# A change to a kernel

A Trainium2 kernel in raw Bass. Each change is traced through the code before it is run; then its result is given, and at the end why.

## The inputs

From the reference program:

~~~python
D_MODEL = 2048
BATCH = 1
SEQ = 256
DEPTH = 1
DIFF_V_DIM = 128
DIFF_QK_DIM = 64
DIFF_WIDTH = D_MODEL // 2
DIFF_HEADS = DIFF_WIDTH // DIFF_V_DIM
FOX_HEAD_DIM = 128
FOX_WIDTH = D_MODEL // 2
FOX_HEADS = FOX_WIDTH // FOX_HEAD_DIM
ROPE_THETA = 500000.0
ROPE_DIM = DIFF_QK_DIM // 4
BLOCK_Q = 128
EPS = 1e-6
SPLIT_SIZES = (
    DIFF_HEADS * 2 * DIFF_QK_DIM,
    DIFF_HEADS * 2 * DIFF_QK_DIM,
    DIFF_WIDTH,
    DIFF_WIDTH,
    FOX_WIDTH,
    FOX_WIDTH,
    FOX_WIDTH,
    FOX_WIDTH,
    FOX_HEADS,
    D_MODEL,
    D_MODEL,
)
N_IN = sum(SPLIT_SIZES)
kernel_name = "hybrid_diffattn_fox_gated_block"
_drawn_inputs = setup_inputs
def setup_inputs(seed: int = 0) -> dict:
    key = jax.random.key(seed)
    ks = jax.random.split(key, 14)
    f32 = jnp.float32
    x = jax.random.normal(ks[0], (BATCH, SEQ, D_MODEL), f32)
    g_norm = 1.0 + 0.02 * jax.random.normal(ks[1], (DEPTH, D_MODEL), f32)
    w_in = jax.random.normal(ks[2], (DEPTH, D_MODEL, N_IN), f32) * D_MODEL ** -0.5
    lambda_q1 = 0.1 * jax.random.normal(ks[3], (DEPTH, DIFF_QK_DIM), f32)
    lambda_k1 = 0.1 * jax.random.normal(ks[4], (DEPTH, DIFF_QK_DIM), f32)
    lambda_q2 = 0.1 * jax.random.normal(ks[5], (DEPTH, DIFF_QK_DIM), f32)
    lambda_k2 = 0.1 * jax.random.normal(ks[6], (DEPTH, DIFF_QK_DIM), f32)
    g_subln = 1.0 + 0.02 * jax.random.normal(ks[7], (DEPTH, DIFF_V_DIM), f32)
    b_forget = jax.random.uniform(ks[8], (DEPTH, FOX_HEADS), f32, minval=1.0, maxval=4.0)
    w_proj_a = jax.random.normal(ks[9], (DEPTH, DIFF_WIDTH, D_MODEL), f32) * DIFF_WIDTH ** -0.5
    w_proj_b = jax.random.normal(ks[10], (DEPTH, FOX_WIDTH, D_MODEL), f32) * FOX_WIDTH ** -0.5
    w_out = jax.random.normal(ks[11], (DEPTH, D_MODEL, D_MODEL), f32) * D_MODEL ** -0.5
    g_final = 1.0 + 0.02 * jax.random.normal(ks[12], (D_MODEL,), f32)
    return {"x": x, "g_norm": g_norm, "w_in": w_in,
            "lambda_q1": lambda_q1, "lambda_k1": lambda_k1,
            "lambda_q2": lambda_q2, "lambda_k2": lambda_k2,
            "g_subln": g_subln, "b_forget": b_forget,
            "w_proj_a": w_proj_a, "w_proj_b": w_proj_b, "w_out": w_out,
            "g_final": g_final}
def setup_inputs(seed=0):
    import zlib
    import numpy as np
    out = dict(_drawn_inputs(seed))
    spreads = {}
    factors = {'g_norm': 4.816,
     'lambda_q1': 8.0,
     'lambda_k1': 5.904,
     'lambda_q2': 8.0,
     'lambda_k2': 2.718,
     'g_subln': 8.0,
     'g_final': 2.903}
    for name, (base, spread) in spreads.items():
        noise = np.random.default_rng([zlib.crc32(name.encode()), seed]).standard_normal(out[name].shape)
        drawn = base * np.exp(spread * noise) if base else spread * noise
        out[name] = __import__('jax').numpy.asarray(drawn.astype(out[name].dtype))
    for name, factor in factors.items():
        out[name] = (out[name] * factor).astype(out[name].dtype)
    return out
~~~

## The kernel

This version passes the check below. Parts that the changes do not touch are left out, as marked.

~~~python
import math
import numpy as np
import concourse.bass as bass
from concourse import mybir
from contextlib import ExitStack
P = 128
D_MODEL = 2048
SEQ = 256
M_TILES = SEQ // P
KT = D_MODEL // P
HEADS = 8
HD = 128
QK = 64
WIDTH = 1024
ROPE_HALF = 8
EPS = 1e-6
NEG = -3.0e38
LAM_INIT = 0.8 - 0.6 * math.exp(-0.3 * 0)
CHUNK = 512
RING = 4
TILES = 8
SPLIT_AHEAD = 4
DIFF_COL = 0
FOX_COL = 4 * WIDTH
FL_COL = 8 * WIDTH
MERGE_COL = FL_COL + HEADS
Q_OFF, K_OFF, V_OFF, G_OFF = 0, WIDTH, 2 * WIDTH, 3 * WIDTH
C_ZERO, C_MASK, C_TRI, C_COS, C_SIN, C_SEL, C_ALL = 0, P, 2 * P, 3 * P, 3 * P + 16, 3 * P + 32, 3 * P + 40
def build(nc, x, g_norm, w_in, lq1, lk1, lq2, lk2, g_subln, b_forget, w_a, w_b, w_out, g_final,
# ... lines 30 to 32 left out
    ALU = mybir.AluOpType
    ACT = mybir.ActivationFunctionType
    AX = mybir.AxisListType
    ds = bass.ds
# ... lines 37 to 42 left out
    c_rows_dram = nc.dram_tensor("c_rows_dram", [HEADS, SEQ], fp32, kind="Internal").ap()
    ctx = ExitStack()
    with ctx:
        def sb(name, shape, dt=fp32):
            return ctx.enter_context(nc.sbuf_tensor(name, shape, dt))
        def bank(name):
            return ctx.enter_context(nc.psum_tensor(name, [P, 512], fp32))
        def sem(name):
            return ctx.enter_context(nc.semaphore(name))
# ... lines 52 to 54 left out
        hT_hi = sb("hT_hi", [P, KT, SEQ], fp32r)
        hT_lo = sb("hT_lo", [P, KT, SEQ], fp32r)
        fox_z = sb("fox_z", [P, M_TILES, 4 * WIDTH])
        diff_z = sb("diff_z", [P, M_TILES, 4 * WIDTH])
# ... lines 59 to 76 left out
        c_nat = sb("c_nat", [P, M_TILES, HEADS])
        c_neg = sb("c_neg", [HEADS, SEQ])
        qkv_nat = sb("qkv_nat", [P, M_TILES, 3, HD])
        qkT_hi = sb("qkT_hi", [P, 2, SEQ], fp32r)
        qkT_lo = sb("qkT_lo", [P, 2, SEQ], fp32r)
        v_hi = sb("v_hi", [P, M_TILES, HD], fp32r)
        v_lo = sb("v_lo", [P, M_TILES, HD], fp32r)
        bias = sb("bias", [P, 3 * P])
        probs = sb("probs", [P, 2, 3 * P])
        wait_slot = sb("wait_slot", [P, 1])
        row_max = sb("row_max", [P, 4])
        neg_max = sb("neg_max", [P, 4])
        sums = sb("sums", [P, 4])
        inv = sb("inv", [P, 4])
        pT_hi = sb("pT_hi", [P, 3 * P], fp32r)
        pT_lo = sb("pT_lo", [P, 3 * P], fp32r)
        gate_tanh = sb("gate_tanh", [P, M_TILES, HD])
        gate = sb("gate", [P, M_TILES, HD])
        og = sb("og", [P, M_TILES, HD])
        o_ssq = sb("o_ssq", [P, M_TILES])
        o_ms = sb("o_ms", [P, M_TILES])
        o_rstd = sb("o_rstd", [P, M_TILES])
# ... lines 99 to 106 left out
        ones = early[:, 4 * P:5 * P]
        gn_rows = early[0:KT, 5 * P:6 * P]
        flT = early[0:2 * HEADS, 6 * P:6 * P + SEQ]
        wfl_parts = qkT_hi[:].rearrange("p i n -> p (i n)")[:, 0:KT * 2 * HEADS + P - 2 * HEADS]
        wfl_v = wfl_parts[:, 0:KT * 2 * HEADS].rearrange("p (k c) -> p k c", c=2 * HEADS)
        mask = consts[:, C_MASK:C_MASK + P]
        zero_mask = consts[:, C_ZERO:C_ZERO + 2 * P]
# ... lines 114 to 124 left out
        Z = [bank(f"Z{i}") for i in range(4)]
        A, B, C, Dk = bank("A"), bank("B"), bank("C"), bank("Dk")
        T_BANKS = [A, B, C, Dk]
        SMALL = 16 * 7
        raw_loaded = [sem(f"raw_loaded{i}") for i in range(RING)]
        hi_ready, lo_ready, w_used = sem("hi_ready"), sem("lo_ready"), sem("w_used")
# ... lines 131 to 138 left out
        wfl_hi_ready, wfl_ready = sem("wfl_hi_ready"), sem("wfl_ready")
        flT_done, flT_ready = sem("flT_done"), sem("flT_ready")
# ... lines 141 to 144 left out
        act_step, dve_step, pool_step = sem("act_step"), sem("dve_step"), sem("pool_step")
        scale_ready, tanh_ready = sem("scale_ready"), sem("tanh_ready")
        qkv_ready, bias_ready = sem("qkv_ready"), sem("bias_ready")
        v_hi_ready, v_ready = sem("v_hi_ready"), sem("v_ready")
        qkT_done, qkT_hi_ready, qkT_ready = sem("qkT_done"), sem("qkT_hi_ready"), sem("qkT_ready")
        scores_done, max_ready, exp_done, probs_ready = sem("scores_done"), sem("max_ready"), sem("exp_done"), sem("probs_ready")
        pT_done, pT_hi_ready, pT_ready, o_done = sem("pT_done"), sem("pT_hi_ready"), sem("pT_ready"), sem("o_done")
        o_ms_ready = sem("o_ms_ready")
        o_squared, o_rstd_ready, og_ready = sem("o_squared"), sem("o_rstd_ready"), sem("og_ready")
        oT_done, oT_hi_ready, oT_lo_ready = sem("oT_done"), sem("oT_hi_ready"), sem("oT_lo_ready")
# ... lines 155 to 163 left out
            def load(c, j, src):
                if not (isinstance(c, int) and 8 * c + j < RING):
                    sp.wait_ge(lo_ready, 8 * c + (j - RING + 1))
                sp.dma_start(w_raw[:, j % RING], src).then_inc(raw_loaded[j % RING], 16)
# ... lines 168 to 195 left out
        def _(pe):
            def split_product(acc, a_hi, a_lo, b_hi, b_lo, first, last):
                pe.matmul(acc, a_hi, b_hi, start=first, stop=False)
                pe.matmul(acc, a_hi, b_lo, start=False, stop=False)
                return pe.matmul(acc, a_lo, b_hi, start=False, stop=last)
            def tile(c, j, pair, stat_hi, stat_lo, k0, first, last):
                pe.wait_ge(hi_ready, 8 * c + (j + 1))
                pe.wait_ge(lo_ready, 8 * c + (j + 1))
                for kk in range(2):
                    for m in range(M_TILES):
                        tok = slice(m * P, (m + 1) * P)
                        mm = split_product(Z[2 * pair + m][:], stat_hi[:, k0 + kk, tok], stat_lo[:, k0 + kk, tok],
                                           w_hi[:, j % RING, kk], w_lo[:, j % RING, kk], first and kk == 0, last and kk == 1)
                mm.then_inc(w_used, 1)
            def banks_free(fill):
                pe.wait_ge(evac[0], fill - 1)
                pe.wait_ge(evac[1], fill - 1)
            def z_tile(c, j, pair):
                tile(c, j, pair, hT_hi, hT_lo, 2 * j, j == 0, j == TILES - 1)
            def x_transposes(j):
                pe.wait_ge(x_loaded[j], 16)
                if j == 3:
                    pe.wait_ge(g_col_ready, 1)
                if j >= 4:
                    pe.wait_ge(xl_ready, j - 3)
                for kk in range(2):
                    for m in range(M_TILES):
                        k = 2 * j + kk
                        mm = pe.transpose(T_BANKS[j % 4][:, (2 * kk + m) * P:(2 * kk + m + 1) * P],
                                          x_sb[:, m, k * P:(k + 1) * P], ident[:])
                mm.then_inc(xT_done, 1)
            def head_transposes(g):
                pe.wait_ge(qkv_ready, g + 1)
                for i in range(2):
                    for m in range(M_TILES):
                        mm = pe.transpose(A[:, (2 * i + m) * P:(2 * i + m + 1) * P], qkv_nat[:, m, i, :], ident[:])
                mm.then_inc(qkT_done, 1)
            def scores(g, maps):
                pe.wait_ge(qkT_ready, g + 1)
                for i in range(maps):
                    part = slice(0, P) if maps == 1 else slice(i * QK, (i + 1) * QK)
                    for q, keys, cols in ((slice(0, P), slice(0, P), slice(0, P)),
                                          (slice(P, 2 * P), slice(0, 2 * P), slice(P, 3 * P))):
                        mm = split_product((B, C)[i][:, cols], qkT_hi[part, 0, q], qkT_lo[part, 0, q],
                                           qkT_hi[part, 1, keys], qkT_lo[part, 1, keys], True, True)
                mm.then_inc(scores_done, 1)
            def prob_transposes(ready, count):
                pe.wait_ge(ready, count)
                for b in range(3):
                    mm = pe.transpose(Dk[:, b * P:(b + 1) * P], probs[:, 0, b * P:(b + 1) * P], ident[:])
                mm.then_inc(pT_done, 1)
            def values(g):
                pe.wait_ge(v_ready, g + 1)
                pe.wait_ge(pT_ready, g + 1)
                for b, (q, k) in enumerate(((0, 0), (1, 0), (1, 1))):
                    cols = slice(b * P, (b + 1) * P)
                    mm = split_product(A[:, q * P:(q + 1) * P], pT_hi[:, cols], pT_lo[:, cols],
                                       v_hi[:, k, :], v_lo[:, k, :], b < 2, b != 1)
                mm.then_inc(o_done, 1)
            def gated_transposes(g):
                pe.wait_ge(og_ready, g + 1)
                for m in range(M_TILES):
                    mm = pe.transpose(Dk[:, m * P:(m + 1) * P], og[:, m, :], ident[:])
                mm.then_inc(oT_done, 1)
            def merged_transposes(n):
                pe.wait_ge(m_ready, n + 1)
                for i in range(4):
                    for m in range(M_TILES):
                        mm = pe.transpose((A, B)[i // 2][:, (2 * (i % 2) + m) * P:(2 * (i % 2) + m + 1) * P],
                                          m_a[:, m, i * P:(i + 1) * P], ident[:])
                mm.then_inc(mT_done, 1)
            pe.wait_ge(ident_ready, 2)
            pe.wait_ge(gn_loaded, 16)
            pe.matmul(Dk[:, 0:KT], gn_rows, ident[0:KT, 0:KT], start=True, stop=True).then_inc(gT_done, 1)
            x_transposes(0)
            x_transposes(1)
# ... lines 272 to 274 left out
                z_tile(0, j, 0)
                if j + 2 < TILES:
                    x_transposes(j + 2)
            pe.wait_ge(wfl_ready, 3)
            for k in range(KT):
                for n, part in enumerate((hT_hi, hT_lo)):
                    mm = pe.matmul(A[:, 0:SEQ], wfl_parts[:, 2 * HEADS * k:2 * HEADS * k + P], part[:, k, :],
                                   start=(k == 0 and n == 0), stop=(k == KT - 1 and n == 1))
            mm.then_inc(flT_done, 1)
            for j in range(TILES):
                z_tile(1, j, 1)
                if j == 0:
                    pe.wait_ge(flT_ready, 1)
                    pe.wait_ge(small_loaded, SMALL)
                    for m in range(M_TILES):
                        mm = pe.matmul(B[:, m * HEADS:(m + 1) * HEADS], flT[:, m * P:(m + 1) * P], sum_parts, start=True, stop=True)
                    mm.then_inc(fl_done, 1)
                if j == 2:
                    pe.wait_ge(log_f_ready, 1)
                    pe.wait_ge(pool_const, 2)
                    pe.matmul(B[:, 0:HEADS], tri, log_f[:, 0, :], start=True, stop=True)
                    pe.matmul(B[:, HEADS:2 * HEADS], ones, log_f[:, 0, :], start=True, stop=False)
                    pe.matmul(B[:, HEADS:2 * HEADS], tri, log_f[:, 1, :], start=False, stop=True).then_inc(c_done, 1)
                if j == 4:
                    pe.wait_ge(c_nat_ready, 1)
                    for m in range(M_TILES):
                        mm = pe.matmul(C[0:HEADS, m * P:(m + 1) * P], c_nat[:, m, :], ident[:], start=True, stop=True)
                    mm.then_inc(cT_done, 1)
            with pe.Fori(1, 4) as i:
                for half in range(2):
# ... lines 305 to 340 left out
            def projection(n):
                for j in range(TILES):
                    if j % 4 == 0:
                        banks_free(2 * n + (24 + j // 4))
                    if j < 4 and isinstance(n, int):
                        pe.wait_ge(oT_lo_ready, HEADS + 2 * j + 2)
                    tile(n + 24, j, j // 4, oT_hi, oT_lo, (HEADS if j < 4 else 0) + 2 * (j % 4), j % 4 == 0, j % 4 == 3)
                    if j == 1 and not isinstance(n, int):
                        merged_transposes(n - 1)
# ... lines 350 to 375 left out
        def _(act):
            def split(c, j):
                act.wait_ge(w_used, 8 * c + (j + 1))
                act.wait_ge(raw_loaded[j % RING], 32 * c + (16 * (2 + (j >= 4))))
                act.activation(w_hi[:, j % RING], w_raw[:, j % RING], ACT.Copy).then_inc(hi_ready, 1)
            def evacuate(c, half, z, col):
                act.wait_ge(w_used, 8 * c + 8)
                act.activation(z[:, 0, ds(col, CHUNK)], Z[2 * half][:], ACT.Copy, scale=rstd[:, 0:1]).then_inc(evac[0], 1)
            def x_part(j):
                act.wait_ge(xT_done, j + 1)
                for kk in range(2):
                    k = 2 * j + kk
                    ins = act.activation(hT_hi[:, k, :], T_BANKS[j % 4][:, kk * SEQ:(kk + 1) * SEQ], ACT.Copy,
                                         scale=g_col[:, k:k + 1])
                ins.then_inc(xh_ready, 1)
# ... lines 391 to 396 left out
            for j in range(TILES):
                if j < 4:
                    x_part(j + 4)
                if j in (4, 5):
                    m = j - 4
                    act.activation(square_out[:, m, :], x_sb[:, m, :], ACT.Square, accum_out=ssq[:, m:m + 1]).then_inc(x_squared, 1)
                if j == 6:
                    act.wait_ge(wfl_loaded, 16)
                    act.activation(wfl_v[:, :, 0:HEADS], wfl, ACT.Copy).then_inc(wfl_hi_ready, 1)
                split(0, j)
            act.wait_ge(rstd_ready, 1)
            evacuate(0, 0, fox_z, 0)
            for j in range(TILES):
                if j == 0:
                    act.wait_ge(fl_ready, 1)
                    act.activation(fl_abs[:], fl[:], ACT.Abs).then_inc(act_step, 1)
                    act.wait_ge(act_step, 1)
                    act.activation(fl_abs[:], fl_abs[:], ACT.Exp, scale=-1.0).then_inc(act_step, 1)
                    act.wait_ge(act_step, 2)
                    act.activation(fl_abs[:], fl_abs[:], ACT.Ln, bias=1.0).then_inc(softplus_ready, 1)
# ... lines 417 to 424 left out
                    for j in range(TILES):
                        split(c, j)
                    evacuate(c, half, fox_z, c * CHUNK)
            def qkT_hi_part(g, q_scale):
                act.wait_ge(qkT_done, g + 1)
                if q_scale is None:
                    act.activation(qkT_hi[:].rearrange("p i n -> p (i n)"), A[:], ACT.Copy).then_inc(qkT_hi_ready, 1)
                else:
                    act.activation(qkT_hi[:, 0, :], A[:, 0:SEQ], ACT.Copy, scale=q_scale)
                    act.activation(qkT_hi[:, 1, :], A[:, SEQ:2 * SEQ], ACT.Copy).then_inc(qkT_hi_ready, 1)
            def pT_hi_part(g):
                act.wait_ge(pT_done, g + 1)
                act.activation(pT_hi[:], Dk[:, 0:3 * P], ACT.Copy).then_inc(pT_hi_ready, 1)
            def tanh(z, h, n):
                act.wait_ge(evac[0], n)
                act.wait_ge(evac[1], n)
                act.activation(gate_tanh[:], z[:, :, ds(h * HD + G_OFF, HD)], ACT.Tanh, scale=0.5).then_inc(tanh_ready, 1)
            def exps(g, maps, scale):
                act.wait_ge(max_ready, g + 1)
                for i in range(maps):
                    act.activation(probs[:, i, 0:P], probs[:, i, 0:P], ACT.Exp, bias=neg_max[:, 2 * i:2 * i + 1],
                                   scale=scale, accum_out=sums[:, 2 * i:2 * i + 1])
                    ins = act.activation(probs[:, i, P:3 * P], probs[:, i, P:3 * P], ACT.Exp,
                                         bias=neg_max[:, 2 * i + 1:2 * i + 2], scale=scale,
                                         accum_out=sums[:, 2 * i + 1:2 * i + 2])
                ins.then_inc(exp_done, 1)
            def gated_hi(g, branch):
                act.wait_ge(oT_done, g + 1)
                act.activation(oT_hi[:, ds(g, 1), :], Dk[:, 0:SEQ].rearrange("p (a n) -> p a n", a=1), ACT.Copy,
                               scale=o_scale[:, branch:branch + 1]).then_inc(oT_hi_ready, 1)
            act.wait_ge(scale_ready, 2)
            with act.Fori(4, 8) as i:
                for half in range(2):
                    c = 2 * i + half
                    for j in range(TILES):
                        if j == 0:
                            qkT_hi_part(c - 8, HD ** -0.5)
                        if j == 4:
                            pT_hi_part(c - 8)
                        if j == 7:
                            gated_hi(c - 8, 0)
                        split(c, j)
# ... lines 467 to 471 left out
            with act.Fori(8, 12) as i:
                for half in range(2):
                    c = 2 * i + half
                    for j in range(TILES):
                        if j == 0:
                            qkT_hi_part(c - 8, None)
                        if j == 4:
                            pT_hi_part(c - 8)
                        if j == 5:
                            act.wait_ge(o_done, c - 7)
                            for m in range(M_TILES):
                                ins = act.activation(gate_tanh[:, m, :], A[:, m * P:(m + 1) * P], ACT.Square,
                                                     accum_out=o_ssq[:, m:m + 1])
                            ins.then_inc(o_squared, 1)
                        if j == 7:
                            gated_hi(c - 8, 1)
# ... lines 488 to 493 left out
            def merged_hi(n):
                act.wait_ge(mT_done, n + 1)
                for b in range(2):
                    act.activation(hT_hi[:, ds(4 * n + 2 * b, 2), :], (A, B)[b][:].rearrange("p (a n) -> p a n", a=2),
                                   ACT.Copy, scale=0.5).then_inc(mT_hi_ready, 1)
            def projection(n):
                for j in range(TILES):
                    if j < 2:
                        z = fox_z[:, :, ds(n * CHUNK + j * D_MODEL, CHUNK)]
                        act.activation(z, z, ACT.Tanh, scale=0.5).then_inc(merge_tanh, 1)
                    if j == 2 and not isinstance(n, int):
                        merged_hi(n - 1)
                    split(n + 24, j)
# ... lines 507 to 511 left out
            def square(m, n):
                act.wait_ge(evac[m], 33 + n)
                act.activation(fox_z[:, 1, m * D_MODEL + n * CHUNK:m * D_MODEL + (n + 1) * CHUNK], y_sb[:, m, n * CHUNK:(n + 1) * CHUNK],
                               ACT.Square, accum_out=y_ssq[:, m, n:n + 1]).then_inc(y_squared, 1)
# ... lines 516 to 538 left out
        def _(dve):
            step = [0]
            def chained(ins):
                step[0] += 1
                ins.then_inc(dve_step, 1)
                dve.wait_ge(dve_step, step[0])
            def split(c, j):
                dve.wait_ge(hi_ready, 8 * c + (j + 5))
                dve.tensor_tensor(w_lo[:, j % RING], w_raw[:, j % RING], w_hi[:, j % RING].bitcast(fp32),
                                  ALU.subtract).then_inc(lo_ready, 1)
            def evacuate(c, half, z, col):
                dve.wait_ge(w_used, 8 * c + 8)
                dve.tensor_scalar(z[:, 1, ds(col, CHUNK)], Z[2 * half + 1][:], rstd[:, 1:2], None,
                                  ALU.mult).then_inc(evac[1], 1)
            def x_part(j):
                dve.wait_ge(xh_ready, j + 1)
                for kk in range(2):
                    k = 2 * j + kk
                    ins = dve.scalar_tensor_tensor(hT_lo[:, k, :], T_BANKS[j % 4][:, kk * SEQ:(kk + 1) * SEQ],
                                                   g_col[:, k:k + 1], hT_hi[:, k, :].bitcast(fp32), ALU.mult, ALU.subtract)
                ins.then_inc(xl_ready, 1)
# ... lines 560 to 580 left out
            for j in range(TILES):
# ... lines 582 to 596 left out
                if j == 4:
                    dve.wait_ge(cT_done, 1)
                    dve.tensor_scalar(c_neg[:], C[0:HEADS, 0:SEQ], -1.0, None, ALU.mult).then_inc(c_neg_ready, 1)
                if j == 5:
                    for i in range(2):
                        dve.tensor_tensor_reduce(lam_tmp[:, i], lam_in[:, 2 * i, :], lam_in[:, 2 * i + 1, :], 1.0, 0.0,
                                                 ALU.mult, ALU.add, lam_dot[:, i:i + 1]).then_inc(lam_dots, 1)
                if j == 7:
                    dve.wait_ge(lam_exps, 1)
                    chained(dve.tensor_tensor(neg_lam[:], lam_exp[:, 1:2], lam_exp[:, 0:1], ALU.subtract))
                    dve.tensor_scalar(neg_lam[:], neg_lam[:], -LAM_INIT, None, ALU.add).then_inc(lam_ready, 1)
                    dve.tensor_scalar(o_scale[:, 1:2], o_scale[:, 1:2], 0.5 * (1.0 - LAM_INIT), None, ALU.mult).then_inc(scale_ready, 1)
                split(1, j)
            evacuate(1, 1, fox_z, CHUNK)
# ... lines 611 to 616 left out
            def masked_max(S, i, add0, add1):
                if i == 0:
                    dve.memset(wait_slot[:], 0.0)
                dve.tensor_tensor_reduce(probs[:, i, 0:P], S[:, 0:P], add0, 1.0, NEG, ALU.add, ALU.max,
                                         row_max[:, 2 * i:2 * i + 1]).then_inc(dve_step, 1)
                dve.tensor_tensor_reduce(probs[:, i, P:3 * P], S[:, P:3 * P], add1, 1.0, NEG, ALU.add, ALU.max,
                                         row_max[:, 2 * i + 1:2 * i + 2]).then_inc(dve_step, 1)
            def qkT_lo_part(g, q_scale):
                dve.wait_ge(qkT_hi_ready, g + 1)
                if q_scale is None:
                    dve.tensor_tensor(qkT_lo[:].rearrange("p i n -> p (i n)"), A[:],
                                      qkT_hi[:].rearrange("p i n -> p (i n)").bitcast(fp32), ALU.subtract).then_inc(qkT_ready, 1)
                else:
                    dve.scalar_tensor_tensor(qkT_lo[:, 0, :], A[:, 0:SEQ], q_scale, qkT_hi[:, 0, :].bitcast(fp32),
                                             ALU.mult, ALU.subtract)
                    dve.tensor_tensor(qkT_lo[:, 1, :], A[:, SEQ:2 * SEQ], qkT_hi[:, 1, :].bitcast(fp32),
                                      ALU.subtract).then_inc(qkT_ready, 1)
            def pT_lo_part(g):
                dve.wait_ge(pT_hi_ready, g + 1)
                dve.tensor_tensor(pT_lo[:], Dk[:, 0:3 * P], pT_hi[:].bitcast(fp32), ALU.subtract).then_inc(pT_ready, 1)
            def gate_product(z, h, g):
                dve.wait_ge(tanh_ready, g + 1)
                dve.scalar_tensor_tensor(gate[:], gate_tanh[:], 1.0, z[:, :, ds(h * HD + G_OFF, HD)],
                                         ALU.add, ALU.mult).then_inc(dve_step, 1)
            def gated_lo(g, branch):
                dve.wait_ge(oT_hi_ready, g + 1)
                dve.scalar_tensor_tensor(oT_lo[:, ds(g, 1), :], Dk[:, 0:SEQ].rearrange("p (a n) -> p a n", a=1),
                                         o_scale[:, branch:branch + 1], oT_hi[:, ds(g, 1), :].bitcast(fp32),
                                         ALU.mult, ALU.subtract).then_inc(oT_lo_ready, 1)
            s0 = step[0]
            with dve.Fori(4, 8) as i:
                for half in range(2):
                    c = 2 * i + half
                    steps = 3 * c + (s0 - 24)
                    for j in range(TILES):
                        if j == 0:
                            qkT_lo_part(c - 8, HD ** -0.5)
                        if j == 1:
                            dve.wait_ge(scores_done, c - 7)
                            dve.wait_ge(bias_ready, 2 * c - 14)
                            masked_max(B, 0, bias[:, 0:P], bias[:, P:3 * P])
                            dve.wait_ge(dve_step, steps + 2)
                            dve.tensor_scalar(neg_max[:, 0:2], row_max[:, 0:2], -1.0, None, ALU.mult).then_inc(max_ready, 1)
                        if j == 3:
                            dve.wait_ge(exp_done, c - 7)
                            dve.reciprocal(inv[:, 0:2], sums[:, 0:2])
                            gate_product(fox_z, c - 8, c - 8)
                        if j == 4:
                            pT_lo_part(c - 8)
                        if j == 5:
                            dve.wait_ge(o_done, c - 7)
                            dve.wait_ge(dve_step, steps + 3)
                            for m in range(M_TILES):
                                ins = dve.scalar_tensor_tensor(og[:, m, :], A[:, m * P:(m + 1) * P], inv[:, m:m + 1],
                                                               gate[:, m, :], ALU.mult, ALU.mult)
                            ins.then_inc(og_ready, 1)
                        if j == 7:
                            gated_lo(c - 8, 0)
# ... lines 675 to 677 left out
            with dve.Fori(8, 12) as i:
                for half in range(2):
                    c = 2 * i + half
                    steps = 9 * c + (s1 - 144)
                    for j in range(TILES):
                        if j == 0:
                            qkT_lo_part(c - 8, None)
                        if j == 1:
                            dve.wait_ge(scores_done, c - 7)
                            for mp, S in enumerate((B, C)):
                                masked_max(S, mp, mask, zero_mask)
                            dve.wait_ge(dve_step, steps + 4)
                            dve.tensor_scalar(neg_max[:], row_max[:], -(QK ** -0.5), None, ALU.mult).then_inc(max_ready, 1)
                        if j == 2:
                            dve.wait_ge(exp_done, c - 7)
                            dve.reciprocal(inv[:], sums[:]).then_inc(dve_step, 1)
                            dve.wait_ge(dve_step, steps + 5)
                            dve.tensor_scalar(inv[:, 2:4], inv[:, 2:4], neg_lam[:, 0:1], None, ALU.mult).then_inc(dve_step, 1)
                            dve.wait_ge(dve_step, steps + 6)
                            for m, sl in enumerate((slice(0, P), slice(P, 3 * P))):
                                dve.tensor_scalar(probs[:, 1, sl], probs[:, 1, sl], inv[:, 2 + m:3 + m], None,
                                                  ALU.mult).then_inc(dve_step, 1)
                            dve.wait_ge(dve_step, steps + 8)
                            for m, sl in enumerate((slice(0, P), slice(P, 3 * P))):
                                ins = dve.scalar_tensor_tensor(probs[:, 0, sl], probs[:, 0, sl], inv[:, m:m + 1],
                                                               probs[:, 1, sl], ALU.mult, ALU.add)
                            ins.then_inc(probs_ready, 1)
                        if j == 3:
                            gate_product(diff_z, c - 16, c - 8)
                        if j == 4:
                            pT_lo_part(c - 8)
                        if j == 5:
                            dve.wait_ge(o_squared, c - 15)
                            dve.tensor_scalar(o_ms[:], o_ssq[:], 1.0 / HD, EPS, ALU.mult, ALU.add).then_inc(o_ms_ready, 1)
                        if j == 6:
                            dve.wait_ge(o_rstd_ready, c - 15)
                            dve.wait_ge(dve_step, steps + 9)
                            for m in range(M_TILES):
                                ins = dve.scalar_tensor_tensor(og[:, m, :], A[:, m * P:(m + 1) * P], o_rstd[:, m:m + 1],
                                                               gate[:, m, :], ALU.mult, ALU.mult)
                            ins.then_inc(og_ready, 1)
                        if j == 7:
                            gated_lo(c - 8, 1)
                        split(c, j)
                    evacuate(c, half, fox_z, c * CHUNK - 16 * CHUNK)
            def merged_lo(n):
                for b in range(2):
                    dve.wait_ge(mT_hi_ready, 2 * n + (b + 1))
                    dve.scalar_tensor_tensor(hT_lo[:, ds(4 * n + 2 * b, 2), :], (A, B)[b][:].rearrange("p (a n) -> p a n", a=2),
                                             0.5, hT_hi[:, ds(4 * n + 2 * b, 2), :].bitcast(fp32),
                                             ALU.mult, ALU.subtract).then_inc(mT_lo_ready, 1)
            def gate_branch(n, branch, dst):
                dve.wait_ge(w_used, 8 * n + (8 * 24 + 4 + 4 * branch))
                dve.wait_ge(merge_tanh, 2 * n + (1 + branch))
                for m in range(M_TILES):
                    dve.scalar_tensor_tensor(dst[:, m, :], fox_z[:, m, ds(n * CHUNK + branch * D_MODEL, CHUNK)], 1.0,
                                             Z[2 * branch + m][:], ALU.add, ALU.mult).then_inc(evac[m], 1)
            def projection(n):
                for j in range(TILES):
                    if j == 2 and not isinstance(n, int):
                        merged_lo(n - 1)
                    split(n + 24, j)
                    if j == 3:
                        gate_branch(n, 0, m_a)
                gate_branch(n, 1, m_b)
                dve.wait_ge(evac[1], 2 * n + 26)
                dve.tensor_tensor(m_a, m_a, m_b, ALU.add).then_inc(m_ready, 1)
# ... lines 745 to 748 left out
            def residual(m, n):
                sl = slice(n * CHUNK, (n + 1) * CHUNK)
                dve.tensor_tensor(y_sb[:, m, sl], Z[2 * (n % 2) + m][:], x_sb[:, m, sl], ALU.add).then_inc(evac[m], 1)
# ... lines 752 to 771 left out
            for m in range(M_TILES):
# ... lines 773 to 781 left out
                dve.scalar_tensor_tensor(yg[:, m, 3 * CHUNK:], y_sb[:, m, 3 * CHUNK:], rstd[:, m:m + 1], rows[:, 3 * CHUNK:],
                                         ALU.mult, ALU.mult).then_inc(out_ready[1], 1)
        @block.gpsimd
        def _(pool):
            step = [0]
            def chained(ins):
                step[0] += 1
                ins.then_inc(pool_step, 1)
                pool.wait_ge(pool_step, step[0])
            pool.memset(ident[:], 0.0).then_inc(ident_ready, 1)
# ... lines 792 to 807 left out
            pool.wait_ge(c_stored, 16)
            pool.dma_start(rows[:], c_rows_dram.rearrange("(a h) n -> a (h n)", a=1).to_broadcast([P, HEADS * SEQ])).then_inc(rows_loaded, 16)
            def past(c):
                pool.wait_ge(w_used, 8 * c - 2)
            def head_copy(z, h, g=None):
                if g is not None:
                    pool.wait_ge(v_ready, g)
                src = z[:, :, 0:3 * WIDTH].rearrange("p m (i n) -> p m i n", i=3)[:, :, :, ds(h * HD, HD)]
                pool.tensor_copy(qkv_nat[:], src).then_inc(qkv_ready, 1)
            def head_v(z, h, g, c=None):
                if c is not None:
                    pool.wait_ge(w_used, 8 * c - 1)
                pool.tensor_copy(v_hi[:], z[:, :, ds(h * HD + V_OFF, HD)]).then_inc(v_hi_ready, 1)
                pool.wait_ge(qkv_ready, g + 1)
                pool.wait_ge(v_hi_ready, g + 1)
                pool.tensor_tensor(v_lo[:], qkv_nat[:, :, 2, :], v_hi[:].bitcast(fp32), ALU.subtract).then_inc(v_ready, 1)
            def head_bias(h, steps):
                for m, sl in enumerate((slice(0, P), slice(P, 3 * P))):
                    n = (m + 1) * P
                    pool.tensor_tensor(bias[:, sl], rows[:].rearrange("p (h n) -> p h n", h=HEADS)[:, ds(h, 1), 0:n],
                                       c_nat[:, m, ds(h, 1)].unsqueeze(2).to_broadcast([P, 1, n]),
                                       ALU.add).then_inc(pool_step, 1)
                pool.wait_ge(pool_step, steps)
                for sl in (slice(0, P), slice(2 * P, 3 * P)):
                    pool.tensor_tensor(bias[:, sl], bias[:, sl], mask, ALU.add).then_inc(bias_ready, 1)
            def evacuated(n):
                pool.wait_ge(evac[0], n)
                pool.wait_ge(evac[1], n)
            evacuated(6)
            pool.wait_ge(rows_loaded, 16)
            pool.wait_ge(c_nat_ready, 1)
            head_copy(fox_z, 0)
            head_bias(0, step[0] + 2)
            head_v(fox_z, 0, 0)
            with pool.Fori(9, 16) as c:
                past(c)
                head_copy(fox_z, c - 8, c - 8)
                head_bias(c - 8, 2 * c + (step[0] + 2 - 16))
                head_v(fox_z, c - 8, c - 8, c)
            step[0] += 2 * HEADS
            evacuated(12)
            for m in range(M_TILES):
# ... lines 850 to 857 left out
                chained(pool.tensor_tensor(x2, rope_t[:, 2], rope_t[:, 3], ALU.add))
            evacuated(14)
            past(16)
            head_copy(diff_z, 0, 8)
            head_v(diff_z, 0, 8, 16)
            def head_rstd(c):
                pool.wait_ge(o_ms_ready, c - 15)
                pool.tensor_tensor(o_rstd[:], o_ms[:], neg_half[:], ALU.pow).then_inc(o_rstd_ready, 1)
            with pool.Fori(16, 23) as c:
                head_rstd(c)
                past(c + 1)
                head_copy(diff_z, c - 15, c - 7)
                head_v(diff_z, c - 15, c - 7, c + 1)
            head_rstd(23)
            pool.wait_ge(gf_loaded, 16)
            for n in range(3):
                sl = slice(n * CHUNK, (n + 1) * CHUNK)
                for m in range(M_TILES):
                    pool.wait_ge(evac[m], 33 + n)
                    pool.tensor_tensor(yg[:, m, sl], y_sb[:, m, sl], rows[:, sl], ALU.mult).then_inc(yg_ready, 1)
            for m in range(M_TILES):
                pool.wait_ge(y_ms_ready, 3 + m)
                pool.tensor_tensor(rstd[:, m:m + 1], ms[:, m:m + 1], neg_half[:, m:m + 1], ALU.pow).then_inc(y_rstd_ready, 1)
def kernel(x, g_norm, w_in, lambda_q1, lambda_k1, lambda_q2, lambda_k2, g_subln, b_forget,
# ... lines 882 to 891 left out
    consts[0:2 * HEADS, C_SEL:C_SEL + HEADS] = np.tile(np.eye(HEADS), (2, 1))
# ... lines 893 to 899 left out
    for name, value in named.items():
        a = np.ascontiguousarray(value)
        arrays[f"in_{name}"] = a
        args.append(nc.dram_tensor(f"in_{name}", a.shape, mybir.dt.from_np(a.dtype), kind="ExternalInput").ap())
    args.append(nc.dram_tensor("out_y", (1, SEQ, D_MODEL), mybir.dt.float32, kind="ExternalOutput").ap())
# ... lines 905 to 908 left out
~~~

## The check

Each version is built for the chip and then run in the instruction-level simulator with its race detector on. The run must end, and the outputs must be finite and agree with the reference within bounds. A version can fail by a data race, a semaphore race, a deadlock, NaN or inf, wrong values, a read of memory that it has not written, or a refusal by the build. The simulator fills memory that was never written with NaN and refuses most reads of bytes that still belong to an earlier tile.

## Change 1, to the kernel above

~~~diff
--- before.py
+++ after.py
@@ -77,10 +77,7 @@
         c_nat = sb("c_nat", [P, M_TILES, HEADS])
         c_neg = sb("c_neg", [HEADS, SEQ])
         qkv_nat = sb("qkv_nat", [P, M_TILES, 3, HD])
-        qkT_hi = sb("qkT_hi", [P, 2, SEQ], fp32r)
-        qkT_lo = sb("qkT_lo", [P, 2, SEQ], fp32r)
-        v_hi = sb("v_hi", [P, M_TILES, HD], fp32r)
-        v_lo = sb("v_lo", [P, M_TILES, HD], fp32r)
+        qkT = sb("qkT", [P, 2, SEQ])
         bias = sb("bias", [P, 3 * P])
         probs = sb("probs", [P, 2, 3 * P])
         wait_slot = sb("wait_slot", [P, 1])
@@ -88,8 +85,8 @@
         neg_max = sb("neg_max", [P, 4])
         sums = sb("sums", [P, 4])
         inv = sb("inv", [P, 4])
-        pT_hi = sb("pT_hi", [P, 3 * P], fp32r)
-        pT_lo = sb("pT_lo", [P, 3 * P], fp32r)
+        pT = sb("pT", [P, 3 * P])
+        wfl_parts = sb("wfl_parts", [P, KT * 2 * HEADS + P - 2 * HEADS], fp32r)
         gate_tanh = sb("gate_tanh", [P, M_TILES, HD])
         gate = sb("gate", [P, M_TILES, HD])
         og = sb("og", [P, M_TILES, HD])
@@ -107,7 +104,6 @@
         ones = early[:, 4 * P:5 * P]
         gn_rows = early[0:KT, 5 * P:6 * P]
         flT = early[0:2 * HEADS, 6 * P:6 * P + SEQ]
-        wfl_parts = qkT_hi[:].rearrange("p i n -> p (i n)")[:, 0:KT * 2 * HEADS + P - 2 * HEADS]
         wfl_v = wfl_parts[:, 0:KT * 2 * HEADS].rearrange("p (k c) -> p k c", c=2 * HEADS)
         mask = consts[:, C_MASK:C_MASK + P]
         zero_mask = consts[:, C_ZERO:C_ZERO + 2 * P]
@@ -145,10 +141,9 @@
         act_step, dve_step, pool_step = sem("act_step"), sem("dve_step"), sem("pool_step")
         scale_ready, tanh_ready = sem("scale_ready"), sem("tanh_ready")
         qkv_ready, bias_ready = sem("qkv_ready"), sem("bias_ready")
-        v_hi_ready, v_ready = sem("v_hi_ready"), sem("v_ready")
-        qkT_done, qkT_hi_ready, qkT_ready = sem("qkT_done"), sem("qkT_hi_ready"), sem("qkT_ready")
+        qkT_done, qT_ready, kT_ready = sem("qkT_done"), sem("qT_ready"), sem("kT_ready")
         scores_done, max_ready, exp_done, probs_ready = sem("scores_done"), sem("max_ready"), sem("exp_done"), sem("probs_ready")
-        pT_done, pT_hi_ready, pT_ready, o_done = sem("pT_done"), sem("pT_hi_ready"), sem("pT_ready"), sem("o_done")
+        pT_done, pT_ready, o_done = sem("pT_done"), sem("pT_ready"), sem("o_done")
         o_ms_ready = sem("o_ms_ready")
         o_squared, o_rstd_ready, og_ready = sem("o_squared"), sem("o_rstd_ready"), sem("og_ready")
         oT_done, oT_hi_ready, oT_lo_ready = sem("oT_done"), sem("oT_hi_ready"), sem("oT_lo_ready")
@@ -231,13 +226,13 @@
                         mm = pe.transpose(A[:, (2 * i + m) * P:(2 * i + m + 1) * P], qkv_nat[:, m, i, :], ident[:])
                 mm.then_inc(qkT_done, 1)
             def scores(g, maps):
-                pe.wait_ge(qkT_ready, g + 1)
+                pe.wait_ge(qT_ready, g + 1)
+                pe.wait_ge(kT_ready, g + 1)
                 for i in range(maps):
                     part = slice(0, P) if maps == 1 else slice(i * QK, (i + 1) * QK)
                     for q, keys, cols in ((slice(0, P), slice(0, P), slice(0, P)),
                                           (slice(P, 2 * P), slice(0, 2 * P), slice(P, 3 * P))):
-                        mm = split_product((B, C)[i][:, cols], qkT_hi[part, 0, q], qkT_lo[part, 0, q],
-                                           qkT_hi[part, 1, keys], qkT_lo[part, 1, keys], True, True)
+                        mm = pe.matmul((B, C)[i][:, cols], qkT[part, 0, q], qkT[part, 1, keys], start=True, stop=True)
                 mm.then_inc(scores_done, 1)
             def prob_transposes(ready, count):
                 pe.wait_ge(ready, count)
@@ -245,12 +240,10 @@
                     mm = pe.transpose(Dk[:, b * P:(b + 1) * P], probs[:, 0, b * P:(b + 1) * P], ident[:])
                 mm.then_inc(pT_done, 1)
             def values(g):
-                pe.wait_ge(v_ready, g + 1)
                 pe.wait_ge(pT_ready, g + 1)
                 for b, (q, k) in enumerate(((0, 0), (1, 0), (1, 1))):
-                    cols = slice(b * P, (b + 1) * P)
-                    mm = split_product(A[:, q * P:(q + 1) * P], pT_hi[:, cols], pT_lo[:, cols],
-                                       v_hi[:, k, :], v_lo[:, k, :], b < 2, b != 1)
+                    mm = pe.matmul(A[:, q * P:(q + 1) * P], pT[:, b * P:(b + 1) * P], qkv_nat[:, k, 2, :],
+                                   start=b < 2, stop=b != 1)
                 mm.then_inc(o_done, 1)
             def gated_transposes(g):
                 pe.wait_ge(og_ready, g + 1)
@@ -275,27 +268,28 @@
                 z_tile(0, j, 0)
                 if j + 2 < TILES:
                     x_transposes(j + 2)
-            pe.wait_ge(wfl_ready, 3)
-            for k in range(KT):
-                for n, part in enumerate((hT_hi, hT_lo)):
-                    mm = pe.matmul(A[:, 0:SEQ], wfl_parts[:, 2 * HEADS * k:2 * HEADS * k + P], part[:, k, :],
-                                   start=(k == 0 and n == 0), stop=(k == KT - 1 and n == 1))
-            mm.then_inc(flT_done, 1)
             for j in range(TILES):
                 z_tile(1, j, 1)
                 if j == 0:
+                    pe.wait_ge(wfl_ready, 3)
+                    for k in range(KT):
+                        for n, part in enumerate((hT_hi, hT_lo)):
+                            mm = pe.matmul(A[:, 0:SEQ], wfl_parts[:, 2 * HEADS * k:2 * HEADS * k + P], part[:, k, :],
+                                           start=(k == 0 and n == 0), stop=(k == KT - 1 and n == 1))
+                    mm.then_inc(flT_done, 1)
+                if j == 1:
                     pe.wait_ge(flT_ready, 1)
                     pe.wait_ge(small_loaded, SMALL)
                     for m in range(M_TILES):
                         mm = pe.matmul(B[:, m * HEADS:(m + 1) * HEADS], flT[:, m * P:(m + 1) * P], sum_parts, start=True, stop=True)
                     mm.then_inc(fl_done, 1)
-                if j == 2:
+                if j == 3:
                     pe.wait_ge(log_f_ready, 1)
                     pe.wait_ge(pool_const, 2)
                     pe.matmul(B[:, 0:HEADS], tri, log_f[:, 0, :], start=True, stop=True)
                     pe.matmul(B[:, HEADS:2 * HEADS], ones, log_f[:, 0, :], start=True, stop=False)
                     pe.matmul(B[:, HEADS:2 * HEADS], tri, log_f[:, 1, :], start=False, stop=True).then_inc(c_done, 1)
-                if j == 4:
+                if j == 5:
                     pe.wait_ge(c_nat_ready, 1)
                     for m in range(M_TILES):
                         mm = pe.matmul(C[0:HEADS, m * P:(m + 1) * P], c_nat[:, m, :], ident[:], start=True, stop=True)
@@ -425,16 +419,12 @@
                     for j in range(TILES):
                         split(c, j)
                     evacuate(c, half, fox_z, c * CHUNK)
-            def qkT_hi_part(g, q_scale):
+            def head_qT(g, q_scale):
                 act.wait_ge(qkT_done, g + 1)
-                if q_scale is None:
-                    act.activation(qkT_hi[:].rearrange("p i n -> p (i n)"), A[:], ACT.Copy).then_inc(qkT_hi_ready, 1)
-                else:
-                    act.activation(qkT_hi[:, 0, :], A[:, 0:SEQ], ACT.Copy, scale=q_scale)
-                    act.activation(qkT_hi[:, 1, :], A[:, SEQ:2 * SEQ], ACT.Copy).then_inc(qkT_hi_ready, 1)
-            def pT_hi_part(g):
+                act.activation(qkT[:, 0, :], A[:, 0:SEQ], ACT.Copy, scale=q_scale).then_inc(qT_ready, 1)
+            def head_pT(g):
                 act.wait_ge(pT_done, g + 1)
-                act.activation(pT_hi[:], Dk[:, 0:3 * P], ACT.Copy).then_inc(pT_hi_ready, 1)
+                act.activation(pT[:], Dk[:, 0:3 * P], ACT.Copy).then_inc(pT_ready, 1)
             def tanh(z, h, n):
                 act.wait_ge(evac[0], n)
                 act.wait_ge(evac[1], n)
@@ -458,9 +448,9 @@
                     c = 2 * i + half
                     for j in range(TILES):
                         if j == 0:
-                            qkT_hi_part(c - 8, HD ** -0.5)
+                            head_qT(c - 8, HD ** -0.5)
                         if j == 4:
-                            pT_hi_part(c - 8)
+                            head_pT(c - 8)
                         if j == 7:
                             gated_hi(c - 8, 0)
                         split(c, j)
@@ -474,9 +464,9 @@
                     c = 2 * i + half
                     for j in range(TILES):
                         if j == 0:
-                            qkT_hi_part(c - 8, None)
+                            head_qT(c - 8, 1.0)
                         if j == 4:
-                            pT_hi_part(c - 8)
+                            head_pT(c - 8)
                         if j == 5:
                             act.wait_ge(o_done, c - 7)
                             for m in range(M_TILES):
@@ -621,19 +611,9 @@
                                          row_max[:, 2 * i:2 * i + 1]).then_inc(dve_step, 1)
                 dve.tensor_tensor_reduce(probs[:, i, P:3 * P], S[:, P:3 * P], add1, 1.0, NEG, ALU.add, ALU.max,
                                          row_max[:, 2 * i + 1:2 * i + 2]).then_inc(dve_step, 1)
-            def qkT_lo_part(g, q_scale):
-                dve.wait_ge(qkT_hi_ready, g + 1)
-                if q_scale is None:
-                    dve.tensor_tensor(qkT_lo[:].rearrange("p i n -> p (i n)"), A[:],
-                                      qkT_hi[:].rearrange("p i n -> p (i n)").bitcast(fp32), ALU.subtract).then_inc(qkT_ready, 1)
-                else:
-                    dve.scalar_tensor_tensor(qkT_lo[:, 0, :], A[:, 0:SEQ], q_scale, qkT_hi[:, 0, :].bitcast(fp32),
-                                             ALU.mult, ALU.subtract)
-                    dve.tensor_tensor(qkT_lo[:, 1, :], A[:, SEQ:2 * SEQ], qkT_hi[:, 1, :].bitcast(fp32),
-                                      ALU.subtract).then_inc(qkT_ready, 1)
-            def pT_lo_part(g):
-                dve.wait_ge(pT_hi_ready, g + 1)
-                dve.tensor_tensor(pT_lo[:], Dk[:, 0:3 * P], pT_hi[:].bitcast(fp32), ALU.subtract).then_inc(pT_ready, 1)
+            def head_kT(g):
+                dve.wait_ge(qkT_done, g + 1)
+                dve.tensor_copy(qkT[:, 1, :], A[:, SEQ:2 * SEQ]).then_inc(kT_ready, 1)
             def gate_product(z, h, g):
                 dve.wait_ge(tanh_ready, g + 1)
                 dve.scalar_tensor_tensor(gate[:], gate_tanh[:], 1.0, z[:, :, ds(h * HD + G_OFF, HD)],
@@ -650,7 +630,7 @@
                     steps = 3 * c + (s0 - 24)
                     for j in range(TILES):
                         if j == 0:
-                            qkT_lo_part(c - 8, HD ** -0.5)
+                            head_kT(c - 8)
                         if j == 1:
                             dve.wait_ge(scores_done, c - 7)
                             dve.wait_ge(bias_ready, 2 * c - 14)
@@ -661,8 +641,6 @@
                             dve.wait_ge(exp_done, c - 7)
                             dve.reciprocal(inv[:, 0:2], sums[:, 0:2])
                             gate_product(fox_z, c - 8, c - 8)
-                        if j == 4:
-                            pT_lo_part(c - 8)
                         if j == 5:
                             dve.wait_ge(o_done, c - 7)
                             dve.wait_ge(dve_step, steps + 3)
@@ -681,7 +659,7 @@
                     steps = 9 * c + (s1 - 144)
                     for j in range(TILES):
                         if j == 0:
-                            qkT_lo_part(c - 8, None)
+                            head_kT(c - 8)
                         if j == 1:
                             dve.wait_ge(scores_done, c - 7)
                             for mp, S in enumerate((B, C)):
@@ -704,8 +682,6 @@
                             ins.then_inc(probs_ready, 1)
                         if j == 3:
                             gate_product(diff_z, c - 16, c - 8)
-                        if j == 4:
-                            pT_lo_part(c - 8)
                         if j == 5:
                             dve.wait_ge(o_squared, c - 15)
                             dve.tensor_scalar(o_ms[:], o_ssq[:], 1.0 / HD, EPS, ALU.mult, ALU.add).then_inc(o_ms_ready, 1)
@@ -808,19 +784,10 @@
             pool.wait_ge(c_stored, 16)
             pool.dma_start(rows[:], c_rows_dram.rearrange("(a h) n -> a (h n)", a=1).to_broadcast([P, HEADS * SEQ])).then_inc(rows_loaded, 16)
             def past(c):
-                pool.wait_ge(w_used, 8 * c - 2)
-            def head_copy(z, h, g=None):
-                if g is not None:
-                    pool.wait_ge(v_ready, g)
+                pool.wait_ge(w_used, 8 * c - 1)
+            def head_copy(z, h):
                 src = z[:, :, 0:3 * WIDTH].rearrange("p m (i n) -> p m i n", i=3)[:, :, :, ds(h * HD, HD)]
                 pool.tensor_copy(qkv_nat[:], src).then_inc(qkv_ready, 1)
-            def head_v(z, h, g, c=None):
-                if c is not None:
-                    pool.wait_ge(w_used, 8 * c - 1)
-                pool.tensor_copy(v_hi[:], z[:, :, ds(h * HD + V_OFF, HD)]).then_inc(v_hi_ready, 1)
-                pool.wait_ge(qkv_ready, g + 1)
-                pool.wait_ge(v_hi_ready, g + 1)
-                pool.tensor_tensor(v_lo[:], qkv_nat[:, :, 2, :], v_hi[:].bitcast(fp32), ALU.subtract).then_inc(v_ready, 1)
             def head_bias(h, steps):
                 for m, sl in enumerate((slice(0, P), slice(P, 3 * P))):
                     n = (m + 1) * P
@@ -838,12 +805,10 @@
             pool.wait_ge(c_nat_ready, 1)
             head_copy(fox_z, 0)
             head_bias(0, step[0] + 2)
-            head_v(fox_z, 0, 0)
             with pool.Fori(9, 16) as c:
                 past(c)
-                head_copy(fox_z, c - 8, c - 8)
+                head_copy(fox_z, c - 8)
                 head_bias(c - 8, 2 * c + (step[0] + 2 - 16))
-                head_v(fox_z, c - 8, c - 8, c)
             step[0] += 2 * HEADS
             evacuated(12)
             for m in range(M_TILES):
@@ -858,16 +823,14 @@
                 chained(pool.tensor_tensor(x2, rope_t[:, 2], rope_t[:, 3], ALU.add))
             evacuated(14)
             past(16)
-            head_copy(diff_z, 0, 8)
-            head_v(diff_z, 0, 8, 16)
+            head_copy(diff_z, 0)
             def head_rstd(c):
                 pool.wait_ge(o_ms_ready, c - 15)
                 pool.tensor_tensor(o_rstd[:], o_ms[:], neg_half[:], ALU.pow).then_inc(o_rstd_ready, 1)
             with pool.Fori(16, 23) as c:
                 head_rstd(c)
                 past(c + 1)
-                head_copy(diff_z, c - 15, c - 7)
-                head_v(diff_z, c - 15, c - 7, c + 1)
+                head_copy(diff_z, c - 15)
             head_rstd(23)
             pool.wait_ge(gf_loaded, 16)
             for n in range(3):
~~~

### Trace

1. Hunks in order.
 - SBUF: `qkT_hi`, `qkT_lo`, `v_hi`, `v_lo`, `pT_hi`, `pT_lo` go. fp32 `qkT` [P,2,256] and `pT` [P,384] come, and fp32r `wfl_parts` [P,368] gets its own bytes.
 - Semaphores: `v_hi_ready`, `v_ready`, `qkT_hi_ready`, `qkT_ready`, `pT_hi_ready` go. `qT_ready` and `kT_ready` come. `pT_ready` stays.
 - PE: `scores` waits on both new semaphores and runs one fp32 matmul per block. `values` reads `pT` and `qkv_nat[:, k, 2, :]`.
 - PE, chunk 1: the forget-gate matmuls (banks A, B, C) each move one tile later.
 - ACT: `head_qT` copies A[:, 0:256]. `head_pT` copies Dk and increments `pT_ready`.
 - DVE: `head_kT` copies A[:, 256:512]. `pT_lo_part` at j == 4 goes from both loops.
 - Pool: `head_v` goes, `past(c)` waits for `8 * c - 1` instead of `8 * c - 2`, and `head_copy` loses its `v_ready` wait.

2. Space and names. Per partition, 2048+2048+1024+1024+1536+1536 = 9216 bytes leave and 2048+1536+1472 = 5056 arrive, so the total shrinks. `wfl_parts` is 16·16+128−16 = 368 wide, and k = 15 reads columns 240..367. `wfl_v` covers 0..255. The writer of 256..367 is in left-out lines; `wfl_ready` reaching 3 stands for it. The name is unchanged, so a writer that uses it still lands in these bytes.

3. Operands. `qkT[64:128, ...]` starts both operands at partition 64, as before. The moving operand is at most 256 columns. fp32 SBUF inputs with fp32 output in PSUM are legal. In `values`, b=0 is a finished group on A[:, 0:128]. b=1 starts A[:, 128:256] and clears the bank's bits, and b=2 adds to the columns b=1 wrote. The sum is right.

4. Can the moved chunk-1 matmuls deadlock? ACT's `split(0, 7)` makes `hi_ready` 12 and DVE's makes `lo_ready` 12. ACT waits `fl_ready` before `split(1, 0)`. PE gives `fl_done` after `z_tile(1, 1)`, which needs counts of 10. `c_done` follows `z_tile(1, 3)`, which needs 12. Both are met without any `split(1, ...)`. `cT_done` follows `z_tile(1, 5)`, which needs 14. DVE waits for it at j == 4 after `split(1, 3)`, when `lo_ready` can be 16. The compute engines close no cycle. Where Pool stores c is left out.

5. Is `qkv_nat` overwritten while `values` reads it? Pool for c=9 waits `w_used` ≥ 71, which is chunk 8, tile 6. The former `v_hi` write used that same `8 * c - 1`, so `values(0)` is ahead of that tile on PE. Matmuls complete in program order, so the overwrite comes after. For c=16 the count is 127, and for c=23 the copy of the last head uses `past(23)` = 183 (loop value 22). The first read of v is covered by `pe.wait_ge(qkv_ready, g + 1)` in `head_transposes`, earlier on PE.

6. `qkT` and `pT` reuse. Writes for head g+1 follow `qkT_done` or `pT_done` of g+1, which PE reaches after `scores(g)` or `values(g)`. Bank A is rewritten by `values(g)` only after `scores(g)` waited on both `qT_ready` and `kT_ready`. Those hazards are ordered.

7. Does anything separate the two reads of bank A? `head_qT` is `act.wait_ge(qkT_done, g + 1)` then a read of A[:, 0:SEQ]. `head_kT` is `dve.wait_ge(qkT_done, g + 1)` then a read of A[:, SEQ:2 * SEQ]. One increment releases both, and neither waits on the other. Previously DVE waited on `qkT_hi_ready`, after ACT's read. The two halves are 1024 bytes each of one 2 KiB bank, on all four quadrants. The Trainium skill's PSUM page says two engines on one bank and quadrant collide even when both read, at disjoint columns. This happens at every head, g=0 included. Whether the simulator reports read against read cannot be told from the printed lines.

8. `pT_ready` formerly came from DVE; which waits leaned on that? In the diff loop DVE ran `gate_product` at j == 3 and then `pT_lo_part` at j == 4. So `pT_ready` → `values` → `o_done` used to imply that `gate_product` had read `gate_tanh`. Now `head_pT` on ACT increments `pT_ready`.

9. ACT at j == 5 in that loop runs `act.wait_ge(o_done, c - 7)` and then writes `gate_tanh[:, m, :]` with Square. DVE's `gate_product(diff_z, c - 16, c - 8)` reads `gate_tanh`. Does another chain order them? For c=16, `o_done` 9 needs `pT_ready` 9 (ACT), `pT_done` 9 and `probs_ready` 1. The last is DVE at j == 2, ahead of `gate_product`.

10. The weight ring could help. ACT's `split(16, 4)` waits `w_used` 133, so tile 4 of chunk 16, which needs `lo_ready` 133. DVE's `split(16, 0)` supplies that, since the split at j gives count 8c+j+5. The raw load it needs waits on `load(17, 0)`: `lo_ready` 8·17−3 = 133, again `split(16, 0)`. Even if `values` sits after tile 5, PE has needed only `lo_ready` 134, from `split(16, 1)`. The first count after `gate_product` is 136 from `split(16, 3)`, needed by tile 7. Step 5 puts `values` before tile 6 is finished, so this chain never covers it.

11. Middle trip c=20: `o_done` 13, `lo_ready` 165 or 166 needed, `gate_product` precedes only 168. Last trip c=23: 189 or 190 against 192. The gap is the same on each. Left-out ACT lines (488 to 493) hold the rest of the j body. The printed code shows no ACT wait on the `dve_step` increment of `gate_product`. Unless one hides there, this is an unordered read and write of the same SBUF bytes.

12. Does the fox loop have the same hole? ACT has no Square into `gate_tanh` there, so `o_done` guards no such write. The og step waits on `dve_step, steps + 3` for its own gate. Bank Dk: DVE's `gated_lo(g)` read precedes `head_kT(g+1)` on DVE, and `scores(g+1)` waits `kT_ready`, so the next `prob_transposes` is still behind it.

13. Weighing. Numerics, space, `qkv_nat` reuse and the moved matmuls hold up. Two orderings were lost. Bank A read by ACT and DVE together from the first head is met first if read pairs count. The Square write of `gate_tanh` against DVE's read in the diff loop is an ordinary SBUF write-after-read with no printed chain. Both belong to the same class, so the forecast is a data race.

Verdict before the run: it fails with a data race (chance of passing: 10 in 100).

### Result

The version failed with a data race.

~~~text
PsumBankConflict: PSUM bank conflict (core 0): Activation READ(A) and the earlier DVE READ(A) both use PSUM bank 4, partitions 0-31, and nothing orders them: the earlier instruction is DVE instruction #111 and engine Activation is only synchronized with DVE instructions through #106.
Prior Instruction I-3487 : DVE TensorCopy wait:S[qkT_done]>=R[DVE_tmp_3484] out=[dt.float32@qkT_set+256:[[512, 128], [1, 256]]] in=[dt.float32@A_set+256:[[512, 128], [1, 256]]]  update:S[kT_ready]++1
Current Instruction I-2677 : ACT Activation wait:S[qkT_done]>=R[Activation_tmp_2674] out=[dt.float32@qkT_set:[[512, 128], [1, 256]]] in=[dt.float32@A_set:[[512, 128], [1, 256]], 0, 0.08838834764831845, 0] func=ActivationFunctionType.Copy  update:S[qT_ready]++1
~~~

## Trying a fix

Step 7 found this: `head_kT`, DVE #111, reads bank A (PSUM bank 4) unordered with ACT's `head_qT`, ACT knowing DVE only through #106. Chaining through `qT_ready` orders both reads. Steps 8–11's `gate_tanh` gap needs ACT to wait for `split(c, 3)`, which follows `gate_product`.

~~~diff
--- before.py
+++ after.py
@@ -470,4 +470,5 @@
                         if j == 5:
                             act.wait_ge(o_done, c - 7)
+                            act.wait_ge(lo_ready, 8 * c + 8)
                             for m in range(M_TILES):
                                 ins = act.activation(gate_tanh[:, m, :], A[:, m * P:(m + 1) * P], ACT.Square,
@@ -613,5 +614,5 @@
                                          row_max[:, 2 * i + 1:2 * i + 2]).then_inc(dve_step, 1)
             def head_kT(g):
-                dve.wait_ge(qkT_done, g + 1)
+                dve.wait_ge(qT_ready, g + 1)
                 dve.tensor_copy(qkT[:, 1, :], A[:, SEQ:2 * SEQ]).then_inc(kT_ready, 1)
             def gate_product(z, h, g):
~~~

`qT_ready` comes after ACT's read of A, and `scores` still waits on both halves. `lo_ready` 8c+8 is `split(c, 3)`, issued after `gate_product`; the `hi_ready` it needs comes from ACT's own earlier `split(c, 3)`. The former `pT_lo_part` at j == 4 already put that split before `o_done`, so no new cycle is likely. Space is unchanged. The remaining risk is an ordering lost in left-out lines, or numerics not yet reached. Chance of passing: 85 in 100.

The patched version passed the check.

The run confirms that the patched version passes the simulator check; it was not run on a chip. Waiting on `qT_ready` cures the bank conflict and gives up only the overlap of the two bank A reads, while both engines keep their copies. The `lo_ready` wait was not tested alone, so its need is unproven. It also holds Square for `split(c, 3)`, one instruction past `gate_product`. That the counts `lo_ready` 8c+8 and its `hi_ready` belong to `split(c, 3)` rests partly on left-out lines, which hold the first splits.

## Why change 1 failed

The deciding rule is on the Trainium skill's PSUM page: two engines may not use one bank and quadrant at the same time, even for two reads of disjoint columns. In the passing kernel DVE's `qkT_lo_part` waited on `qkT_hi_ready`, incremented by the last read of A in ACT's `qkT_hi_part`. A chip would be harmed too: by the same page overlapping reads raise `PSUM_COLLISION` and mostly return wrong data.

The trace in hindsight. The forecast was right, and step 7 decided it. The result settles that step's doubt whether the simulator reports read against read: it does.

Steps 8 to 11 stay unsettled. Their counts recompute: 133 and 134 against 136 for c=16, 165 and 166 against 168 for c=20, 189 and 190 against 192 for c=23. The run stopped at the first fault. The patched version closes that gap whether or not a left-out line already did.

Step 5's place for `values` is inferred from the old `8 * c - 1`, because the PE loops are left out. Steps 2, 4 and 9 to 12 also lean on left-out lines.

To carry over. When a change takes away the order between two engines' accesses to PSUM, as when a split-and-subtract pair becomes two independent copies, check whether both touch one bank in the same quadrant with no wait between them: disjoint columns and read-only access do not make that safe. Check also which later writes leaned on the removed engine's increment.
